# A change to a kernel

A Trainium2 kernel in Tile for eight cores. Each change is traced through the code before it is run; then its result is given, and at the end why.

## The inputs

From the reference program:

~~~python
D_MODEL = 2048
BATCH = 1
SEQ = 256
DEPTH = 2
N_META = 16
D_MIX = 2 * D_MODEL
EPS = 1e-6
POOL_WIDTH = D_MIX // 4
POOL_WINDOWS = (2, 4, 8, 16)
POOL_GROUP = POOL_WIDTH // 4
SSD_WIDTH = D_MIX // 2
SSD_HEADDIM = 64
SSD_HEADS = SSD_WIDTH // SSD_HEADDIM
SSD_GROUPS = 4
SSD_STATE = 128
SSD_CONV = 4
SSD_CHUNK = 128
SSD_CONV_DIM = SSD_WIDTH + 2 * SSD_GROUPS * SSD_STATE
ATTN_WIDTH = D_MIX // 4
ATTN_HEADDIM = 128
ATTN_HEADS = ATTN_WIDTH // ATTN_HEADDIM
ATTN_KV_HEADS = 2
IDX_HEADS = 16
IDX_HEADDIM = 64
INDEX_TOPK = 256
Q_BLOCK = 128
ROPE_THETA = 500000.0
ROPE_FRACTION = 4
SPLIT_SIZES = (POOL_WIDTH, POOL_WIDTH,
               SSD_WIDTH, SSD_CONV_DIM, SSD_HEADS,
               ATTN_HEADS * ATTN_HEADDIM,
               ATTN_KV_HEADS * ATTN_HEADDIM,
               ATTN_KV_HEADS * ATTN_HEADDIM,
               ATTN_WIDTH,
               IDX_HEADS * IDX_HEADDIM, IDX_HEADDIM, IDX_HEADS)
D_IN = sum(SPLIT_SIZES)
def setup_float32(seed: int = 0) -> dict:
    key = jax.random.key(0)
    ks = jax.random.split(key, 14)
    f = jnp.float32
    x = jax.random.normal(ks[0], (BATCH, SEQ, D_MODEL), f)
    meta_tokens = jax.random.normal(ks[1], (N_META, D_MODEL), f)
    pre_norm_w = 1.0 + 0.1 * jax.random.normal(ks[2], (DEPTH, D_MODEL), f)
    post_norm_w = 1.0 + 0.1 * jax.random.normal(ks[3], (DEPTH, D_MODEL), f)
    w_in = jax.random.normal(ks[4], (DEPTH, D_MODEL, D_IN), f) * D_MODEL ** -0.5
    pool_w = jax.random.normal(ks[5], (DEPTH, len(POOL_WINDOWS), POOL_GROUP, POOL_GROUP), f) * POOL_GROUP ** -0.5
    pool_scale = 1.0 + 0.1 * jax.random.normal(ks[6], (DEPTH, POOL_WIDTH), f)
    conv_w = jax.random.normal(ks[7], (DEPTH, SSD_CONV, SSD_CONV_DIM), f) * SSD_CONV ** -0.5
    conv_b = 0.01 * jax.random.normal(ks[8], (DEPTH, SSD_CONV_DIM), f)
    dt0 = jnp.exp(jax.random.uniform(ks[9], (DEPTH, SSD_HEADS), f)
                  * (math.log(0.1) - math.log(0.001)) + math.log(0.001))
    dt_bias = dt0 + jnp.log(-jnp.expm1(-dt0))
    a_log = jnp.log(jax.random.uniform(ks[10], (DEPTH, SSD_HEADS), f, minval=1.0, maxval=16.0))
    d_skip = 1.0 + 0.1 * jax.random.normal(ks[11], (DEPTH, SSD_HEADS), f)
    ssd_norm_w = 1.0 + 0.1 * jax.random.normal(ks[12], (DEPTH, SSD_WIDTH), f)
    w_out = jax.random.normal(ks[13], (DEPTH, D_MIX, D_MODEL), f) * D_MIX ** -0.5
    return {'x': x, 'meta_tokens': meta_tokens, 'pre_norm_w': pre_norm_w, 'post_norm_w': post_norm_w,
            'w_in': w_in, 'pool_w': pool_w, 'pool_scale': pool_scale, 'conv_w': conv_w, 'conv_b': conv_b,
            'dt_bias': dt_bias, 'a_log': a_log, 'd_skip': d_skip, 'ssd_norm_w': ssd_norm_w, 'w_out': w_out}
def setup_float32(seed=0):
    import zlib
    import numpy as np
    out = dict(_drawn_inputs(seed))
    spreads = {}
    factors = {'conv_b': 4.119}
    for name, (base, spread) in spreads.items():
        noise = np.random.default_rng([zlib.crc32(name.encode()), seed]).standard_normal(out[name].shape)
        drawn = base * np.exp(spread * noise) if base else spread * noise
        out[name] = __import__('jax').numpy.asarray(drawn.astype(out[name].dtype))
    for name, factor in factors.items():
        out[name] = (out[name] * factor).astype(out[name].dtype)
    return out
def setup_inputs():
    return {k: jnp.asarray(v).astype(jnp.bfloat16) for k, v in setup_float32(0).items()}
~~~

## The kernel

This version passes the check below. Parts that the changes do not touch are left out, as marked.

~~~python
import math
import numpy as np
import ml_dtypes
from concourse import mybir, bass
BF = mybir.dt.bfloat16
F32 = mybir.dt.float32
AF = mybir.ActivationFunctionType
OP = mybir.AluOpType
AX = mybir.AxisListType
G8 = [list(range(8))]
T = 272
TT = [(0, 128), (128, 128), (256, 16)]
D = 2048
NK = 16
NEG = -1.0e30
GONE = -3.0e38
# ... lines 17 to 27 left out
def _consts():
    t = np.arange(T)
    ident = np.eye(128, dtype=np.float32)
    ones = np.ones((128, 128), np.float32)
    pq = np.zeros((128, 128), np.float32)
# ... lines 33 to 40 left out
    dk = np.zeros((128, 128), np.float32)
    pk = np.zeros((128, 128), np.float32)
    for i in range(64):
        dk[i, i] = dk[i, 64 + i] = 1.0
    pk[:64, :64] = pi[:64, :64]
    pk[:64, 64:] = pi[:64, :64]
    delta = np.zeros((128, 34), np.float32)
# ... lines 48 to 57 left out
    def rope(rot, d, reps):
        half = rot // 2
        inv = np.power(np.float32(500000.0), -(np.arange(half, dtype=np.float32) * 2.0 / rot)).astype(np.float32)
        ang = t.astype(np.float32)[None, :] * inv[:, None]
        c = np.ones((d, T), np.float32)
        s = np.zeros((d, T), np.float32)
        c[:half] = np.cos(ang)
        c[half:rot] = np.cos(ang)
        s[:half] = np.sin(ang)
        s[half:rot] = np.sin(ang)
        return np.tile(c, (reps, 1)), np.tile(s, (reps, 1))
# ... lines 69 to 74 left out
    pcb = np.zeros((8, 128, 3 * T + 34), np.float32)
    pcf = np.zeros((8, 128, T + 128), np.float32)
# ... lines 77 to 90 left out
def kernel(tc, ins, outs):
# ... lines 92 to 106 left out
    with es:
        cpool = es.enter_context(tc.sbuf_pool(name="cpool", bufs=1))
        wpool = es.enter_context(tc.sbuf_pool(name="wpool", bufs=1))
        wk = es.enter_context(tc.sbuf_pool(name="wk", bufs=1))
# ... lines 111 to 114 left out
        def ps_mm(shape, dt=F32, name="pmm"):
            return psA.tile(shape, dt, name=name, tag="mm")
        def ps_ix(shape, dt=F32, name="pix"):
            return psI.tile(shape, dt, name=name, tag="ix")
        def ps_cv(shape, dt=F32, name="pcv"):
            return psC.tile(shape, dt, name=name, tag="cv")
        def ps_at(shape, dt=F32, name="pat"):
# ... lines 122 to 132 left out
        xpool = p0.enter_context(tc.sbuf_pool(name="xpool", bufs=1))
        paced = []
        def wdma(out_, in_, depth=3):
            i = nc.sync.dma_start(out=out_, in_=in_)
            if len(paced) >= depth:
                tc.add_manual_dep(i.ins, paced[-depth].ins.name,
                                  mybir.DependencyInfo(mybir.DependencyClass.Sync, mybir.DependencyReason.DATA), reason="pace")
# ... lines 140 to 145 stand in the diff
            nc.sync.dma_start(out=xt[0][16:128, cs], in_=ins["x"][0, 0:112, cs])
            if h == 0:
                nc.scalar.dma_start(out=idt[:], in_=id_d[:, :])
                nc.scalar.dma_start(out=pw0[:], in_=ins["pre_norm_w"][0].rearrange("(m p) -> m p", p=128))
            nc.scalar.dma_start(out=xt[0][0:16, cs], in_=ins["meta_tokens"][:, cs])
            nc.scalar.dma_start(out=xt[1][:, cs], in_=ins["x"][0, 112:240, cs])
            nc.sync.dma_start(out=xt[2][0:16, cs], in_=ins["x"][0, 240:256, cs])
        lnexp_set()
# ... lines 154 to 161 stand in the diff
        ident, ones, identf = idt[:], C("ones"), idtf[:]
        epst = cpool.tile([128, 1], F32, name="epst")
        nc.vector.memset(epst[:], EPS)
# ... lines 165 to 170 left out
        def load_w(l, name, segs, width, pieces=2):
            t = wpool.tile([128, NK, width], BF, name=f"w{l}_{name}", tag=f"w_{name}")
# ... lines 173 to 190 left out
        def load_params(l):
            q = nc.gpsimd
            pr = cpool.tile([50, 128], BF, name=f"p{l}_rows")
# ... lines 194 to 209 left out
        def prep_params(l):
            d = P[l]
            pt = ps_cv([128, 50], BF, name="ppar")
            nc.tensor.transpose(pt[:], d["rows"][:], ident[:50, :50])
            c = cpool.tile([128, 56], F32, name=f"p{l}_cols")
            nc.vector.tensor_copy(c[:, 0:50], pt[:])
            for i in range(2):
                for hh in range(2):
                    nc.vector.tensor_copy(c[hh * 64:hh * 64 + 64, 50 + i:51 + i], d["ab"][hh * 64:hh * 64 + 64, 8 + 2 * i + hh:9 + 2 * i + hh])
            d["prew"], d["postw"] = c[:, 0:16], c[:, 16:32]
            d["cw"] = [[c[:, 32 + 4 * i + k:33 + 4 * i + k] for k in range(4)] + [c[:, 44 + i:45 + i]] for i in range(3)]
            nc.vector.tensor_scalar(out=c[:, 52:55], in0=c[:, 44:47], scalar1=40.0, scalar2=None, op0=OP.add)
            d["cb40"] = [c[:, 52 + i:53 + i] for i in range(3)]
            d["sc"] = [c[:, 47 + i:48 + i] for i in range(5)]
            dg = cpool.tile([128, 3, 4, 128], BF, name=f"diag{l}", tag="diag")
            for i in (0, 1, 2):
                eng = nc.vector if l == 0 and i < 2 else nc.gpsimd
                for k in range(4):
                    eng.tensor_scalar(out=dg[:, i, k, :], in0=ident, scalar1=d["cw"][i][k], scalar2=None, op0=OP.mult)
            d["diag"] = dg
        def load_rest(l, after=None):
# ... lines 231 to 245 left out
        pcb = cpool.tile([128, 3 * T + 34], BF, name="pcb")
        pcf = cpool.tile([128, T + 128], F32, name="pcf")
# ... lines 248 to 253 left out
        def load_cols(l, nm):
            c0, n = {"iq": (sp * 128 + 9760, 128), "bc": (par * 512 + grp * 128 + 6144, 128), "pv": (sp * 128, 128),
# ... lines 256 to 271 left out
        Cq, Sq, Ci, Si = (cf[:, i * T:(i + 1) * T] for i in range(4))
        es.enter_context(tc.manual_schedule(engines={mybir.EngineType.PE, mybir.EngineType.DVE}))
        prewf = cpool.tile([128, NK], F32, name="prewf")
        pw_w = ps_mm([128, T], name="pwarm")
# ... lines 276 to 283 left out
        junk = xpool.tile([128, D], BF, name="junk")
        for i, (t0, n) in enumerate(TT):
            aord(nc.scalar.activation(junk[:n, :], xt[i][:n, :], AF.Square, accum_out=ss0[:n, i:i + 1]))
        for i, (t0, n) in enumerate(TT):
            aord(nc.scalar.activation(rs0[:n, i:i + 1], ss0[:n, i:i + 1], AF.Ln, bias=epst[:n], scale=1.0 / D))
            aord(nc.scalar.activation(rs0[:n, i:i + 1], rs0[:n, i:i + 1], AF.Exp, scale=-0.5))
        rsr = xpool.tile([128, 8, 34], F32, name="rsr0", tag="rsr")
        prr = ps_cv([128, T], name="prr")
        def first_rs():
            for i, (t0, n) in enumerate(TT):
                dr = xpool.tile([128, 128], F32, name=f"dr{i}")
                nc.vector.tensor_scalar(out=dr[:n, :n], in0=identf[:n, :n], scalar1=rs0[:n, i:i + 1], scalar2=None, op0=OP.mult)
                nc.tensor.matmul(prr[:, t0:t0 + n], lhsT=onesf[:n, :], rhs=dr[:n, :n], start=True, stop=True)
            nc.vector.tensor_copy(rsr[:].rearrange("p r f -> p (r f)"), prr[:])
# ... lines 298 to 304 stand in the diff
            for nm in ("z", "aq", "pg", "ag"):
                load_cols(0, nm)
            load_params(1)
            nc.sync.dma_start(out=xo[0][0:34, :], in_=ins["x"][0, bass.ds(34 * (sp * 7 // 8) + 18 * ((sp + 7) // 8), 34), :])
            nc.sync.dma_start(out=xo[0][34:50, :], in_=ins["meta_tokens"][:, :])
            load_rest(0)
        def load_next():
            load_small(1)
            for nm in ("iq", "bc", "pv", "x", "aq", "z", "pg", "ag"):
# ... lines 314 to 322 left out
        class Bg:
# ... lines 324 to 326 left out
            def gen(self):
                for nm, w, c0, evac in self.items:
                    ps = ps_mm([128, T], name="pproj")
# ... lines 330 to 343 left out
            def to(self, n):
                while self.n < n and self.step():
                    pass
# ... lines 347 to 350 left out
            def flush(self):
                if self.side is not None:
# ... lines 353 to 356 left out
        def sigmoid(src, bias40, nm):
            sg = wk.tile([128, T], F32, name=nm, tag="sg", bufs=2)
# ... lines 359 to 361 left out
            nc.scalar.activation(sg[:], sg[:], AF.Exp, scale=-1.0)
            return sg
        def warm(n):
# ... lines 365 to 370 stand in the diff
                urhs = lambda k: uT[:, k, :]
            else:
                urhs = lambda k: u_all[k // 8][:, :, (k % 8) * 34:(k % 8 + 1) * 34]
            rrow = rsr[:].rearrange("p r f -> p (r f)")
            p = P[l]
            Wl = W[l]
            TAGS = {"bcy_all": "big1", "osb_t": "big1", "orvp": "kv_all", "orv1": "yg", "orv2": "bcg", "ot0": "E0", "ot1": "E1", "ot2": "E2", "ot3": "E3", "hb": "ub", "sq": "sqt", "sq2": "sqt", "ysq": "sqt", "selb": "rp1", "rsg": "srs", "tp": "tp", "hp": "kv_all2", "ssr": "work0", "ss_all": "work1"}
# ... lines 378 to 413 stand in the diff
                hold["iq"] = ps
            def ev_x(i):
                def f(ps):
                    nc.vector.memset(xps[i][:, 0:3], 0.0)
# ... lines 418 to 424 stand in the diff
            def ev_gate(nm):
                def f(ps):
                    zr = wt([128, T], BF, nm + "r")
                    nc.vector.tensor_tensor(out=zr[:], in0=ps[:], in1=rrow, op=OP.mult)
                    hold[nm] = zr
                    hold[nm + "s"] = sigmoid(zr[:], c40[:], "sg" + nm)
                return f
            def ev_silu(outap, nm):
                def f(ps):
                    zr = wt([128, T], BF, nm)
                    nc.vector.tensor_tensor(out=zr[:], in0=ps[:], in1=rrow, op=OP.mult)
                    sg = sigmoid(zr[:], c40[:], "sg" + nm)
                    nc.gpsimd.tensor_tensor(out=outap, in0=zr[:], in1=sg[:], op=OP.mult)
                return f
            tiles = {"small": ("small", 0, ev_small), "iq": ("iq", 0, ev_iq), "bc": ("bc", 0, ev_x(2)), "pv": ("pv", 0, ev_pv),
                     "x0": ("x", 0, ev_x(0)), "x1": ("x", 128, ev_x(1)),
                     "z0": ("z", 0, ev_silu(zs[:, 0, :], "zr0")), "z1": ("z", 128, ev_silu(zs[:, 1, :], "zr1")), "aq": ("aq", 0, ev_aq),
                     "pg": ("pg", 0, ev_gate("pg")), "ag": ("ag", 0, ev_gate("ag"))}
            order = ["small", "iq", "bc", "pv", "x0", "x1"] if l else ["x0", "x1", "small", "iq", "bc", "pv"]
            order += ["z0", "z1", "aq", "pg", "ag"]
            bg = Bg([(nm,) + tiles[nm] for nm in order])
            end = {nm: 16 * (i + 1) for i, nm in enumerate(order)}
            S, I, B, V, X0, X1, AQ = (end[nm] for nm in ("small", "iq", "bc", "pv", "x0", "x1", "aq"))
            events = []
            def on(pos):
                def deco(f):
                    events.append((pos, len(events), f))
                    return f
                return deco
            chunks = [(0, 3), (3, 3), (6, 2)]
            Es, dws, rws, Ms, Pts = [], {}, [], [], []
            n_ = {}
# ... lines 457 to 474 stand in the diff
            @on(S + 10)
# ... lines 476 to 482 stand in the diff
                aord(nc.scalar.activation(dab[:], dtr[:], AF.Abs))
                aord(nc.scalar.activation(dab[:], dab[:], AF.Exp, scale=-1.0))
# ... lines 485 to 488 left out
            @on(S + 18)
            def _():
                dt = n_["dt"] = wt([128, 3, 4], F32, "dt")
                nc.vector.scalar_tensor_tensor(out=dt[:], in0=n_["dtr"][:], scalar=0.0, in1=n_["dab"][:], op0=OP.max, op1=OP.add)
                da = wt([128, 3, 4], F32, "da")
# ... lines 494 to 514 stand in the diff
                    o = (0, 272, 416)[i]
                    nc.scalar.activation(nd[:n, o:o + T - t0], pd[:n, t0:], AF.Relu, scale=-1.0, bias=ccol[:n, i, h:h + 1])
                nc.scalar.activation(E[:, 0:416], nd[:, 0:416], AF.Exp, scale=-1.0)
# ... lines 518 to 524 stand in the diff
                with tc.collective(replica_groups=G8, shared_outs=[qi_r[:]], sems=1, stream="b") as cc:
                    (rc,) = cc.sems
                    inc = cc.remote_dma_broadcast_einops(qi_r[:], qi[:], remote_sem=rc, rearrange="R p S f -> S p R f")
                    cc.wait_inc(rc, inc, acquire=[qi_r[:]])
                with tc.collective(replica_groups=G8, shared_outs=[kv_all[:]], sems=1, stream="a") as cc:
                    (rc,) = cc.sems
                    inc = cc.remote_dma_broadcast_einops(kv_all[:], smb[0:64, :], remote_sem=rc, repeat="R p f -> S p R f")
# ... lines 532 to 553 stand in the diff
                def _():
                    pc = ps_cv([128, T], name="pconv")
# ... lines 556 to 558 left out
                @on(c1)
                def _():
                    pc, sg = n_["pc", i]
                    nc.vector.scalar_tensor_tensor(out=outap, in0=pc[:], scalar=p["cw"][i][4], in1=sg[:], op0=OP.add, op1=OP.mult)
            conv(2, B + 6, B + 18, bcy[:, 0, :])
            conv(0, X0 + (10 if l else 24), X0 + (24 if l else 38), xs[:, 0, :])
            conv(1, X1 + (10 if l else 16), X1 + (24 if l else 30), xs[:, 1, :])
# ... lines 566 to 572 stand in the diff
                else:
                    nc.vector.tensor_scalar(out=rw[:m, :], in0=pr[:m, :], scalar1=0.0, scalar2=None, op0=OP.max)
                rws.append((rw, m, dws[h2, c]))
# ... lines 576 to 618 stand in the diff
                    (rc,) = cc.sems
                    inc = cc.remote_dma_broadcast_einops(bcy_all[:], bcy[:].rearrange("p a t -> p (a t)"), remote_sem=rc, repeat="R p f -> S p R f")
                    cc.wait_inc(rc, inc, acquire=[bcy_all[:]])
# ... lines 622 to 641 stand in the diff
                rope(n_["kT"][:], n_["kraw"][:], n_["kraw"][:], C("pq"), Cq, Sq, ps_at)
            if l == 0:
                on(I)(load_next)
                on(X1 + 90)(lambda: prep_params(1))
                on(X1 + 100)(own_residual)
            G = V + (36 if l else 30)
            @on(G)
            def _():
                bcg = n_["bcg"] = wt([128, 2, 2 * T], BF, "bcg")
                nc.vector.tensor_copy(bcg[:], n_["bcy_all"][:, bass.ds((vp // 2) * 2, 2), :])
            @on(G + 3)
            def _():
                bcg = n_["bcg"]
                Bt, Ct = bcg[:, 0, 0:T], bcg[:, 1, 0:T]
# ... lines 656 to 668 stand in the diff
                    Ms.append(M)
# ... lines 670 to 696 stand in the diff
                nc.scalar.activation(ysq[:, i, :], yg[:, i, :], AF.Square)
            for i in range(2):
                on(Q + 3 * i)(lambda i=i: ssd_out(i))
# ... lines 700 to 722 stand in the diff
                with tc.collective(replica_groups=G8, shared_outs=[mt_all[:]], sems=1, stream="a") as cc:
# ... lines 724 to 750 stand in the diff
            def _():
                for Pt, st, qn, kend in Pts:
                    nc.vector.reciprocal(st[:qn, 3:4], st[:qn, 2:3])
                    nc.vector.tensor_scalar(out=Pt[:qn, :kend], in0=Pt[:qn, :kend], scalar1=st[:qn, 3:4], scalar2=None, op0=OP.mult)
            @on(AQ + 25)
            def _():
# ... lines 757 to 767 stand in the diff
                pz = n_["pz"] = ps_cv([128, T], name="pz")
                for i in range(2):
                    nc.tensor.matmul(pz[:], lhsT=Wl["pw"][:, i, :], rhs=n_["bcg"][:, i, T:2 * T], start=i == 0, stop=i == 1)
# ... lines 771 to 777 stand in the diff
                zp = wt([128, T], BF, "pgs")
                nc.vector.scalar_tensor_tensor(out=zp[:], in0=n_["pz"][:], scalar=p["sc"][0], in1=hold["pg"][:], op0=OP.mult, op1=OP.mult)
                nc.vector.tensor_tensor(out=mix[:, 0, :], in0=zp[:], in1=hold["pgs"][:], op=OP.mult)
                for i in range(2):
                    nc.vector.scalar_tensor_tensor(out=mix[:, 1 + i, :], in0=yg[:, i, :], scalar=p["sc"][1 + i], in1=rsg[:], op0=OP.mult, op1=OP.mult)
            for pos, _i, f in sorted(events, key=lambda e: e[:2]):
                bg.to(pos)
                f()
# ... lines 786 to 792 stand in the diff
            for m in range(5):
                pre[m] = obank(m)
# ... lines 795 to 797 left out
            nc.vector.tensor_tensor(out=zo[:], in0=po_at[:], in1=hold["ag"][:], op=OP.mult)
            nc.vector.tensor_tensor(out=mix[:, 3, :], in0=zo[:], in1=hold["ags"][:], op=OP.mult)
# ... lines 800 to 803 left out
            t1 = wt([128, 16, 34], F32, "nt1")
# ... lines 805 to 817 left out
            for pc in range(4):
                for m4 in range(4):
                    m = pc * 4 + m4
                    if m in pre:
                        po_, k0 = pre[m], 3
                    else:
                        po_, k0 = obank(m), 0
# ... lines 825 to 832 left out
                with tc.collective(replica_groups=G8, shared_outs=[orv[pc]], sems=1, stream="ab"[pc % 2]) as cc:
                    (rc,) = cc.sems
                    inc = cc.remote_dma_broadcast_einops(orv[pc], osb_t[:, pc], remote_sem=rc, rearrange="R p S f -> S p R f")
                    cc.wait_inc(rc, inc, acquire=[orv[pc]])
# ... lines 837 to 858 left out
            if l == 0:
# ... lines 860 to 865 left out
                for h in range(2):
                    nc.vector.tensor_tensor(out=ub[:, h], in0=tp[:, H[h], :], in1=hp[:, H[h], :], op=OP.add)
                    with tc.collective(replica_groups=G8, shared_outs=[u_all[h][:]], sems=1, stream="ab"[h]) as cc:
                        (rc,) = cc.sems
                        inc = cc.remote_dma_broadcast_einops(u_all[h][:], ub[:, h].rearrange("p m f -> p (m f)"), remote_sem=rc, repeat="R p f -> S p R f")
                        cc.wait_inc(rc, inc, acquire=[u_all[h][:]])
# ... lines 872 to 883 left out
                with tc.collective(replica_groups=G8, shared_outs=[rsr[:]], sems=1, stream="a") as cc:
                    (rc,) = cc.sems
                    inc = cc.remote_dma_broadcast_einops(rsr[:], r2[:], remote_sem=rc, repeat="R p f -> S p R f")
                    cc.wait_inc(rc, inc, acquire=[rsr[:]])
            else:
# ... lines 889 to 899 left out
                for a in range(4):
# ... lines 901 to 908 left out
                    with tc.collective(replica_groups=G8, shared_outs=[oq[a]], sems=1, stream="ab"[a % 2]) as cc:
                        (rc,) = cc.sems
                        inc = cc.remote_dma_broadcast_einops(oq[a], ot[:], remote_sem=rc, repeat="R p f -> S p R f")
                        cc.wait_inc(rc, inc, acquire=[oq[a]])
# ... lines 913 to 915 left out
~~~

## The check

Each version is built for the chip and then run in the instruction-level simulator with its race detector on. The run must end, and the outputs must be finite and agree with the reference within bounds. A version can fail by a data race, a semaphore race, a deadlock, NaN or inf, wrong values, a read of memory that it has not written, or a refusal by the build. The simulator fills memory that was never written with NaN and refuses most reads of bytes that still belong to an earlier tile. Tile gives a tile its slot at its first write; tiles of one tag take their slots in the order in which the code first writes them, while other ready work may be reordered; a deadlock over slots is found when the kernel is built.

## Change 1, to the kernel above

~~~diff
--- before.py
+++ after.py
@@ -140,6 +140,9 @@
             paced.append(i)
         xt = [xpool.tile([128, D], BF, name=f"xt{i}", tag=f"xt{i}") for i in range(3)]
         idt = cpool.tile([128, 128], BF, name="idt")
+        wz = xpool.tile([128, T], BF, name="wz")
+        nc.vector.memset(wz[:], 0.0)
+        nc.vector.memset(xt[2][:], 0.0)
         pw0 = cpool.tile([16, 128], BF, name="pw0")
         for h in range(2):
             cs = slice(h * 1024, (h + 1) * 1024)
@@ -154,8 +157,6 @@
         idtf = cpool.tile([128, 128], F32, name="idtf")
         nc.scalar.dma_start(out=idtf[:], in_=idf_d[:, :])
         cb = cpool.tile([128, cb_np.shape[1]], BF, name="cb")
-        wz = xpool.tile([128, T], BF, name="wz")
-        nc.vector.memset(wz[:], 0.0)
         def C(n, w=None):
             o, k = off[n]
             return cb[:, o:o + (w or k)]
@@ -298,7 +299,7 @@
         def first_u(m):
             pt = ps_ix([128, T], BF, name="ptx")
             for i, (t0, n) in enumerate(TT):
-                nc.tensor.transpose(pt[:, t0:t0 + n], xt[i][:n, m * 128:(m + 1) * 128], ident[:n, :n])
+                nc.tensor.matmul(pt[:, t0:t0 + n], lhsT=xt[i][:, m * 128:(m + 1) * 128], rhs=ident[:, :n], is_transpose=True, start=True, stop=True)
             nc.vector.tensor_scalar(out=uT[:, m, :], in0=pt[:], scalar1=prewf[:, m:m + 1], scalar2=None, op0=OP.mult)
         def load_late():
             xo[0] = xpool.tile([128, D], BF, name="xo", tag="xt0")
@@ -365,6 +366,27 @@
             pw = ps_mm([128, T], name="pwarm")
             for _ in range(n):
                 nc.tensor.matmul(pw[:], lhsT=ident, rhs=cb[:, 0:T], start=True, stop=True)
+        def zp(shape, dt, name, z=None):
+            t = wk.tile(shape, dt, name=name)
+            if z is not None:
+                nc.gpsimd.memset(t[z], 0.0)
+            return t
+        ALL = slice(None)
+        smf = zp([128, 384], F32, "smf", ALL)
+        ik_all = zp([128, T], BF, "ik_all", ALL)
+        iw_r = zp([128, 8, 34], BF, "iw_r", ALL)
+        pvb = zp([128, 384], BF, "pvb", (ALL, slice(T, 384)))
+        ki2 = [zp([128, T], BF, "ki2a", slice(64, 128)), zp([128, T], BF, "ki2b", slice(0, 64))]
+        dw_p = zp([128, 6, 66], BF, "dw", ALL)
+        work_p = [zp([128, T], F32, f"work{i}", ALL if i else None) for i in range(2)]
+        selm = zp([128, 384], BF, "selm", ALL)
+        vraw = zp([128, 384], BF, "vraw", (ALL, slice(T, 384)))
+        xs_p = zp([128, 2 * T + 112], BF, "xs", (ALL, slice(2 * T, 2 * T + 112)))
+        M_p = [zp([128, 432], BF, f"M{h}", (ALL, slice(416, 432))) for h in range(4)]
+        xdt = zp([128, 3, 4, 128], BF, "xdt", ALL)
+        qT = zp([128, 384], BF, "qT", (ALL, slice(T, 384)))
+        maskT = zp([128, 3, 384], BF, "maskT", (ALL, ALL, slice(T, 384)))
+        Pt_p = [zp([128, T if q < 2 else 384], BF, f"Pt{q}", None if q < 2 else (ALL, slice(T, 384))) for q in range(3)]
         for l in range(2):
             cur[0] = l
             if l == 0:
@@ -378,36 +400,35 @@
             def wt(shape, dt, name):
                 return wk.tile(shape, dt, name=name, tag=TAGS.get(name, name))
             def rope(outap, x_, xb, perm, cc, s_, pst):
+                parts = [slice(0, 64), slice(64, 128)] if isinstance(outap, list) else [slice(0, 128)]
+                outs_ = outap if isinstance(outap, list) else [outap]
                 psw = pst([128, T], name="psw")
                 nc.tensor.matmul(psw[:], lhsT=perm, rhs=xb, start=True, stop=True)
                 t1 = wt([128, T], F32, "rp1")
                 t2 = wt([128, T], F32, "rp2")
                 nc.vector.tensor_tensor(out=t1[:], in0=x_, in1=cc, op=OP.mult)
                 nc.vector.tensor_tensor(out=t2[:], in0=psw[:], in1=s_, op=OP.mult)
-                return nc.vector.tensor_tensor(out=outap, in0=t1[:], in1=t2[:], op=OP.add)
+                for o_, q_ in zip(outs_, parts):
+                    i_ = nc.vector.tensor_tensor(out=o_, in0=t1[q_], in1=t2[q_], op=OP.add)
+                return i_
             smb = wt([128, T], BF, "smb")
-            smf = wt([128, 384], F32, "smf")
             crs = wt([128, T], F32, "crs")
             srs = wt([128, T], F32, "srs")
             iqb = wt([128, T], BF, "iqb")
             qi = wt([128, 8, 34], BF, "qi")
             kv_all = wt([64, 8, T], BF, "kv_all")
-            ik_all = wt([64, T], BF, "ik_all")
             qi_r = wt([128, 8, 34], BF, "qi_r")
-            iw_r = wt([2, 8, 34], BF, "iw_r")
             xps = [wt([128, T + 3], BF, f"xpad{i}") for i in range(3)]
-            pvb = wt([128, T], BF, "pvb")
             aqb = wt([128, T], BF, "aqb")
             zs = wt([128, 2, T], BF, "zs")
             hold = {}
             def ev_small(ps):
-                nc.vector.memset(smf[64:96, T:384], 0.0)
                 nc.vector.tensor_tensor(out=smb[:], in0=ps[:], in1=rrow, op=OP.mult)
-                with tc.collective(replica_groups=G8, shared_outs=[ik_all[:], iw_r[:]], sems=1, stream="a") as cc:
+                with tc.collective(replica_groups=G8, shared_outs=[ik_all[0:64, :], iw_r[0:2]], sems=1, stream="a") as cc:
                     (rc,) = cc.sems
-                    inc = cc.remote_dma_broadcast_einops(ik_all[:], smb[96:104, :], remote_sem=rc, repeat="R p f -> S (R p) f")
-                    inc += cc.remote_dma_broadcast_einops(iw_r[:], smb[104:106, :].rearrange("p (s f) -> p s f", s=8), remote_sem=rc, rearrange="R p S f -> S p R f")
-                    cc.wait_inc(rc, inc, acquire=[ik_all[:], iw_r[:]])
+                    inc = cc.remote_dma_broadcast_einops(ik_all[0:64, :], smb[96:104, :], remote_sem=rc, repeat="R p f -> S (R p) f")
+                    inc += cc.remote_dma_broadcast_einops(iw_r[0:2], smb[104:106, :].rearrange("p (s f) -> p s f", s=8), remote_sem=rc, rearrange="R p S f -> S p R f")
+                    cc.wait_inc(rc, inc, acquire=[ik_all[0:64, :], iw_r[0:2]])
                 nc.vector.tensor_tensor(out=smf[64:96, 0:T], in0=ps[64:96, :], in1=rrow[64:96, :], op=OP.mult)
             def ev_iq(ps):
                 nc.scalar.copy(iqb[:], ps[:])
@@ -418,7 +439,7 @@
                     nc.vector.tensor_tensor(out=xps[i][:, 3:], in0=ps[:], in1=rrow, op=OP.mult)
                 return f
             def ev_pv(ps):
-                nc.vector.tensor_tensor(out=pvb[:], in0=ps[:], in1=rrow, op=OP.mult)
+                nc.vector.tensor_tensor(out=pvb[:, :T], in0=ps[:], in1=rrow, op=OP.mult)
             def ev_aq(ps):
                 nc.scalar.copy(aqb[:], ps[:])
                 hold["aq"] = ps
@@ -457,18 +478,16 @@
             scale = 128.0 ** -0.5
             U = Ut
             bcy = wt([128, 2, T], BF, "bcy")
-            xs = wt([128, 2, T], BF, "xs")
+            xs = xs_p[:, 0:2 * T].rearrange("p (j t) -> p j t", j=2)
             if l == 0:
                 triangles()
                 for m in range(NK):
                     first_u(m)
-                    if m >= 12:
-                        bg.to((m - 11) * 3)
-                prep_params(0)
+                    nc.tensor.matmul(pw_w[:, 0:128], lhsT=wz[:, 0:128], rhs=wz[:, 0:128], start=True, stop=True)
                 load_late()
-                bg.to(14)
-                first_rs()
-            @on(16)
+                on(28)(first_rs)
+                on(30)(lambda: prep_params(0))
+            @on(S)
             def _():
                 nc.gpsimd.tensor_tensor(out=crs[:], in0=Cq, in1=rrow, op=OP.mult)
                 nc.gpsimd.tensor_tensor(out=srs[:], in0=Sq, in1=rrow, op=OP.mult)
@@ -476,7 +495,7 @@
             def _():
                 pdt = ps_cv([128, 3, 4], name="pdt")
                 for i in range(3):
-                    nc.tensor.matmul(pdt[:, i, :], lhsT=smf[64:68, i * 128:(i + 1) * 128], rhs=identf[64:68, 64:68], start=True, stop=True)
+                    nc.tensor.matmul(pdt[:, i, :], lhsT=smf[:, i * 128:(i + 1) * 128], rhs=identf[:, 64:68], start=True, stop=True)
                 dtr = wt([128, 3, 4], F32, "dtr")
                 nc.vector.tensor_tensor(out=dtr[:], in0=pdt[:], in1=p["ab"][:, 4:8].unsqueeze(1).broadcast_to([128, 3, 4]), op=OP.add)
                 dab = wt([128, 3, 4], F32, "dab")
@@ -494,21 +513,20 @@
                 nc.vector.scalar_tensor_tensor(out=da[:], in0=dt[:], scalar=-1.0, in1=n_["Aex"][:].unsqueeze(1).broadcast_to([128, 3, 4]), op0=OP.mult, op1=OP.mult)
                 n_["dab16"] = wt([128, 3, 4], BF, "dab16")
                 nc.vector.tensor_copy(n_["dab16"][:], da[:])
-            @on(S + 36)
+            @on(S + 26)
             def _():
                 ccol = n_["ccol"] = wt([128, 3, 4], F32, "ccol")
                 pcc = ps_cv([128, 3, 4], name="pcc")
                 for b, (s0, sn) in enumerate(TT):
                     for i in range(b + 1):
-                        n = TT[i][1]
-                        nc.tensor.matmul(pcc[:sn, b, :], lhsT=U[:n, i, s0:s0 + sn], rhs=n_["dab16"][:n, i, :], start=i == 0, stop=i == b)
+                        nc.tensor.matmul(pcc[:sn, b, :], lhsT=U[:, i, s0:s0 + sn], rhs=n_["dab16"][:, i, :], start=i == 0, stop=i == b)
                 nc.vector.tensor_copy(ccol[:, 0:2, :], pcc[:, 0:2, :])
                 nc.vector.tensor_copy(ccol[:16, 2, :], pcc[:16, 2, :])
             def decay(h):
                 ccol = n_["ccol"]
                 pd = ps_cv([128, T], name="pd")
                 for i, (t0, n) in enumerate(TT):
-                    nc.tensor.matmul(pd[:, t0:], lhsT=n_["dab16"][:n, i, h:h + 1].broadcast_to([n, 128]), rhs=U[:n, i, t0:], start=i == 0, stop=i == 2)
+                    nc.tensor.matmul(pd[:, t0:], lhsT=n_["dab16"][:, i, h:h + 1].broadcast_to([128, 128]), rhs=U[:, i, t0:], start=i == 0, stop=i == 2)
                 nd = wk.tile([128, 432], F32, name=f"nd{h}", tag="nd", bufs=2)
                 E = wt([128, 432], BF, f"E{h}")
                 for i, (t0, n) in enumerate(TT):
@@ -518,7 +536,7 @@
                 nc.scalar.activation(E[:16, 416:432], nd[:16, 416:432], AF.Exp, scale=-1.0)
                 Es.append(E)
             for h in range(4):
-                on(V + 14 + 4 * h)(lambda h=h: decay(h))
+                on(S + 28 + 4 * h)(lambda h=h: decay(h))
             @on(I + 6)
             def _():
                 rope(qi[:].rearrange("p s f -> p (s f)"), hold["iq"][:], iqb[:], C("pi"), Ci, Si, ps_ix)
@@ -532,22 +550,21 @@
                     cc.wait_inc(rc, inc, acquire=[kv_all[:]])
             @on(I + 20)
             def _():
-                ki2 = n_["ki2"] = wt([128, T], BF, "ki2")
                 pk1 = ps_ix([128, T], name="pk1")
-                nc.tensor.matmul(pk1[:], lhsT=C("dk")[:64], rhs=ik_all[:], start=True, stop=True)
-                ki_done = rope(ki2[:], pk1[:], ik_all[:], C("pk")[:64], Ci, Si, ps_ix)
+                nc.tensor.matmul(pk1[:], lhsT=C("dk"), rhs=ik_all[:], start=True, stop=True)
+                ki_done = rope([ki2[0][0:64], ki2[1][64:128]], pk1[:], ik_all[:], C("pk"), Ci, Si, ps_ix)
                 if l == 1:
                     load_rest(1, ki_done)
                 pw_ = ps_ix([128, 3, 2], name="pw_")
                 wcol = wt([128, 3, 2], F32, "wcol")
                 for c, (r0, nr) in enumerate(chunks):
-                    nc.tensor.matmul(pw_[:nr * 34, c, :], lhsT=iw_r[:, r0:r0 + nr, :].rearrange("p r f -> p (r f)"), rhs=ident[0:2, 0:2], start=True, stop=True)
+                    nc.tensor.matmul(pw_[:nr * 34, c, :], lhsT=iw_r[:, r0:r0 + nr, :].rearrange("p r f -> p (r f)"), rhs=ident[:, 0:2], start=True, stop=True)
                 nc.vector.tensor_copy(wcol[:102, 0:2, :], pw_[:102, 0:2, :])
                 nc.vector.tensor_copy(wcol[:68, 2, :], pw_[:68, 2, :])
                 for h2 in range(2):
                     for c, (r0, nr) in enumerate(chunks):
-                        dw = wt([128, 34], BF, f"dw{h2}{c}")
-                        nc.gpsimd.tensor_scalar(out=dw[:nr * 34, :], in0=C("delta")[:nr * 34, :], scalar1=wcol[:nr * 34, c, h2:h2 + 1], scalar2=None, op0=OP.mult)
+                        dw = dw_p[:, 3 * h2 + c, :]
+                        nc.gpsimd.tensor_scalar(out=dw[:nr * 34, 0:34], in0=C("delta")[:nr * 34, :], scalar1=wcol[:nr * 34, c, h2:h2 + 1], scalar2=None, op0=OP.mult)
                         dws[h2, c] = dw
             def conv(i, c0, c1, outap):
                 @on(c0)
@@ -566,7 +583,7 @@
             def score(h2, c, r0, nr):
                 m = nr * 34
                 pr = ps_ix([128, T], name="pr")
-                nc.tensor.matmul(pr[:m, :], lhsT=qi_r[h2 * 64:(h2 + 1) * 64, r0:r0 + nr, :].rearrange("p r f -> p (r f)"), rhs=n_["ki2"][h2 * 64:(h2 + 1) * 64, :], start=True, stop=True)
+                nc.tensor.matmul(pr[:m, :], lhsT=qi_r[:, r0:r0 + nr, :].rearrange("p r f -> p (r f)"), rhs=ki2[h2][:], start=True, stop=True)
                 rw = wt([128, T], BF, f"rw{h2}{c}")
                 if (h2 + c) % 2:
                     nc.scalar.activation(rw[:m, :], pr[:m, :], AF.Relu)
@@ -576,43 +593,40 @@
             for h2 in range(2):
                 for c, (r0, nr) in enumerate(chunks):
                     on(I + 28 + 2 * (3 * h2 + c))(lambda a=(h2, c, r0, nr): score(*a))
-            work = [wt([34, T], F32, f"work{i}") for i in range(2)]
+            work = [w_[:34, :] for w_ in work_p]
             m8 = [wt([34, 8], F32, f"m8{i}") for i in range(2)]
             selb = wt([34, T], F32, "selb")
-            selm = wt([34, 384], BF, "selm")
             def topk_steps():
                 for i in range(TOPK // 8):
                     a, b = work[i % 2], work[(i + 1) % 2]
-                    nc.vector.max(out=m8[i % 2][:], in_=a[:])
+                    nc.vector.max(out=m8[i % 2][:], in_=a)
                     yield 1
-                    nc.vector.match_replace(out=b[:], in_to_replace=m8[i % 2][:], in_values=a[:], imm_value=GONE)
+                    nc.vector.match_replace(out=b, in_to_replace=m8[i % 2][:], in_values=a, imm_value=GONE)
                     yield 1
-                nc.vector.tensor_scalar(out=selb[:], in0=work[0][:], scalar1=-2.0e38, scalar2=NEG, op0=OP.is_gt, op1=OP.mult)
+                nc.vector.tensor_scalar(out=selb[:], in0=work[0], scalar1=-2.0e38, scalar2=NEG, op0=OP.is_gt, op1=OP.mult)
                 yield 1
-                nc.vector.tensor_tensor(out=selm[:, :T], in0=selb[:], in1=pcf[:34, :T], op=OP.min)
+                nc.vector.tensor_tensor(out=selm[:34, :T], in0=selb[:], in1=pcf[:34, :T], op=OP.min)
                 yield 1
             @on(I + 42)
             def _():
-                psc = ps_ix([34, T], name="psc")
+                psc = ps_ix([66, T], name="psc")
                 for i, (rw, m, dw) in enumerate(rws):
                     nc.tensor.matmul(psc[:], lhsT=dw[:m, :], rhs=rw[:m, :], start=i == 0, stop=i == 5)
-                nc.vector.tensor_tensor(out=work[0][:], in0=psc[:], in1=pcf[:34, :T], op=OP.add)
-                nc.vector.memset(selm[:, T:], 0.0)
+                nc.vector.tensor_tensor(out=work[0], in0=psc[:34, :], in1=pcf[:34, :T], op=OP.add)
                 bg.side = topk_steps()
                 bg.every = 3 if l else 2
             @on(V + 5)
             def _():
                 pvt_ps = ps_cv([128, 3, 128], BF, name="pvt_ps")
                 pvt = n_["pvt"] = wt([128, 3, 128], BF, "pvt")
-                for i, (t0, n) in enumerate(TT):
-                    nc.tensor.transpose(pvt_ps[:n, i, :], pvb[:, t0:t0 + n], ident)
-                nc.scalar.copy(pvt[:, 0:2, :], pvt_ps[:, 0:2, :])
-                nc.scalar.copy(pvt[:16, 2, :], pvt_ps[:16, 2, :])
+                for i in range(3):
+                    nc.tensor.transpose(pvt_ps[:, i, :], pvb[:, i * 128:(i + 1) * 128], ident)
+                nc.scalar.copy(pvt[:], pvt_ps[:])
             @on(V + 11)
             def _():
                 py = ps_cv([128, T], name="py")
                 for i, (t0, n) in enumerate(TT):
-                    nc.tensor.matmul(py[:, t0:], lhsT=n_["pvt"][:n, i, :], rhs=pcb[:n, i * T + t0:(i + 1) * T], start=i == 0, stop=i == 2)
+                    nc.tensor.matmul(py[:, t0:], lhsT=n_["pvt"][:, i, :], rhs=pcb[:, i * T + t0:(i + 1) * T], start=i == 0, stop=i == 2)
                 nc.scalar.copy(bcy[:, 1, :], py[:])
                 bcy_all = n_["bcy_all"] = wt([128, 8, 2 * T], BF, "bcy_all")
                 with tc.collective(replica_groups=G8, shared_outs=[bcy_all[:]], sems=1, stream="b") as cc:
@@ -622,20 +636,18 @@
             @on(I + 52)
             def _():
                 kraw = n_["kraw"] = wt([128, T], BF, "kraw")
-                vraw = n_["vraw"] = wt([64, 2, T], BF, "vraw")
                 kv4 = (gp // 4) * 4
                 nc.gpsimd.tensor_copy(kraw[0:64, :], kv_all[:, bass.ds(kv4, 1), :].rearrange("p a t -> p (a t)"))
                 nc.gpsimd.tensor_copy(kraw[64:128, :], kv_all[:, bass.ds(kv4 + 1, 1), :].rearrange("p a t -> p (a t)"))
-                nc.gpsimd.tensor_copy(vraw[:], kv_all[:, bass.ds(kv4 + 2, 2), :])
+                nc.gpsimd.tensor_copy(vraw[0:64, :T], kv_all[:, bass.ds(kv4 + 2, 1), :].rearrange("p a t -> p (a t)"))
+                nc.gpsimd.tensor_copy(vraw[64:128, :T], kv_all[:, bass.ds(kv4 + 3, 1), :].rearrange("p a t -> p (a t)"))
             @on(I + 64)
             def _():
                 vt = n_["vt"] = wt([128, 3, 128], BF, "vt")
                 pv = ps_at([128, 3, 128], BF, name="pv")
-                for i, (t0, n) in enumerate(TT):
-                    for j in range(2):
-                        nc.tensor.transpose(pv[:n, i, j * 64:(j + 1) * 64], n_["vraw"][:, j, t0:t0 + n], ident[:64, :64])
-                nc.scalar.copy(vt[:, 0:2, :], pv[:, 0:2, :])
-                nc.scalar.copy(vt[:16, 2, :], pv[:16, 2, :])
+                for i in range(3):
+                    nc.tensor.transpose(pv[:, i, :], vraw[:, i * 128:(i + 1) * 128], ident)
+                nc.scalar.copy(vt[:], pv[:])
             @on(I + 70)
             def _():
                 n_["kT"] = wt([128, T], BF, "kT")
@@ -656,13 +668,13 @@
                 gps = ps_cv([128, 432], name="gps")
                 nc.tensor.matmul(gps[:, 0:272], lhsT=Bt[:, 0:128], rhs=Ct, start=True, stop=True)
                 nc.tensor.matmul(gps[:, 272:416], lhsT=Bt[:, 128:256], rhs=Ct[:, 128:272], start=True, stop=True)
-                nc.tensor.matmul(gps[:16, 416:432], lhsT=Bt[:, 256:272], rhs=Ct[:, 256:272], start=True, stop=True)
+                nc.tensor.matmul(gps[:, 416:432], lhsT=bcg[:, 0, 256:384], rhs=Ct[:, 256:272], start=True, stop=True)
                 gmk = wt([128, 432], BF, "gmk")
                 nc.vector.tensor_tensor(out=gmk[:, 0:272], in0=gps[:, 0:272], in1=Ut[:, 0, :], op=OP.mult)
                 nc.vector.tensor_tensor(out=gmk[:, 272:416], in0=gps[:, 272:416], in1=Ut[:, 1, 128:272], op=OP.mult)
                 nc.vector.tensor_tensor(out=gmk[:16, 416:432], in0=gps[:16, 416:432], in1=Ut[:16, 2, 256:272], op=OP.mult)
                 for h in range(4):
-                    M = wt([128, 432], BF, f"M{h}")
+                    M = M_p[h]
                     eng = nc.vector if h < 3 else nc.gpsimd
                     eng.tensor_tensor(out=M[:, 0:416], in0=Es[h][:, 0:416], in1=gmk[:, 0:416], op=OP.mult)
                     eng.tensor_tensor(out=M[:16, 416:432], in0=Es[h][:16, 416:432], in1=gmk[:16, 416:432], op=OP.mult)
@@ -670,27 +682,23 @@
             Q = max(G + 20, X1 + 36)
             @on(max(Q - 8, X1 + 28))
             def _():
-                xdt = n_["xdt"] = wt([128, 3, 256], BF, "xdt")
                 px = ps_cv([128, 3, 256], BF, name="px")
-                for i, (t0, n) in enumerate(TT):
+                for i in range(3):
                     for j in range(2):
-                        nc.tensor.transpose(px[:n, i, j * 128:(j + 1) * 128], xs[:, j, t0:t0 + n], ident)
-                for n, a, b in ((128, 0, 2), (16, 2, 3)):
-                    nc.vector.tensor_tensor(out=xdt[:n, a:b, :].rearrange("p i (h c) -> p (i h) c", h=4), in0=px[:n, a:b, :].rearrange("p i (h c) -> p (i h) c", h=4),
-                                            in1=n_["dt"][:n, a:b, :].rearrange("p i h -> p (i h)").unsqueeze(2).broadcast_to([n, 4 * (b - a), 64]), op=OP.mult)
+                        nc.tensor.transpose(px[:, i, j * 128:(j + 1) * 128], xs_p[:, j * T + i * 128:j * T + (i + 1) * 128], ident)
+                for hh in range(2):
+                    nc.vector.tensor_tensor(out=xdt[:, :, hh::2, hh * 64:hh * 64 + 64], in0=px[:].rearrange("p i (h c) -> p i h c", h=4)[:, :, hh::2, :],
+                                            in1=n_["dt"][:, :, hh::2].unsqueeze(3).broadcast_to([128, 3, 2, 64]), op=OP.mult)
             yg = wt([128, 2, T], F32, "yg")
             ysq = wt([128, 2, T], BF, "ysq")
             def ssd_out(i):
                 pyd = ps_cv([128, T], name="pyd")
-                xdt = n_["xdt"]
                 for hh in range(2):
                     h = 2 * i + hh
-                    o = pyd[hh * 64:(hh + 1) * 64, :]
                     M = Ms[h]
-                    c0 = h * 64
-                    nc.tensor.matmul(o, lhsT=xdt[:, 0, c0:c0 + 64], rhs=M[:, 0:272], start=True, stop=False)
-                    nc.tensor.matmul(o[:, 128:272], lhsT=xdt[:, 1, c0:c0 + 64], rhs=M[:, 272:416], start=False, stop=False)
-                    nc.tensor.matmul(o[:, 256:272], lhsT=xdt[:16, 2, c0:c0 + 64], rhs=M[:16, 416:432], start=False, stop=True)
+                    nc.tensor.matmul(pyd[:], lhsT=xdt[:, 0, h, :], rhs=M[:, 0:272], start=hh == 0, stop=False)
+                    nc.tensor.matmul(pyd[:, 128:272], lhsT=xdt[:, 1, h, :], rhs=M[:, 272:416], start=False, stop=False)
+                    nc.tensor.matmul(pyd[:, 256:272], lhsT=xdt[:, 2, h, :], rhs=M[:, 416:432], start=False, stop=hh == 1)
                 nc.vector.scalar_tensor_tensor(out=yg[:, i, :], in0=xs[:, i, :], scalar=p["sc"][3 + i], in1=pyd[:], op0=OP.mult, op1=OP.add)
             def ssd_gate(i):
                 nc.vector.tensor_tensor(out=yg[:, i, :], in0=yg[:, i, :], in1=zs[:, i, :], op=OP.mult)
@@ -700,23 +708,22 @@
                 on(Q + 5 + 3 * i)(lambda i=i: ssd_gate(i))
             @on(Q + 14)
             def _():
-                pss = ps_cv([1, T], name="pss")
+                pss = ps_cv([128, T], name="pss")
                 for i in range(2):
-                    nc.tensor.matmul(pss[:], lhsT=ones[:, 0:1], rhs=ysq[:, i, :], start=i == 0, stop=i == 1)
-                ssr = wt([1, T], F32, "ssr")
-                nc.vector.tensor_copy(ssr[:], pss[:])
-                ss_all = n_["ss_all"] = wt([8, T], F32, "ss_all")
-                with tc.collective(replica_groups=G8, shared_outs=[ss_all[:]], sems=1, stream="b") as cc:
+                    nc.tensor.matmul(pss[:], lhsT=ones, rhs=ysq[:, i, :], start=i == 0, stop=i == 1)
+                ssr, ss_all = work_p[0][0:1, :], work_p[1][0:8, :]
+                nc.vector.tensor_copy(ssr, pss[0:1, :])
+                with tc.collective(replica_groups=G8, shared_outs=[ss_all], sems=1, stream="b") as cc:
                     (rc,) = cc.sems
-                    inc = cc.remote_dma_broadcast_einops(ss_all[:], ssr[:], remote_sem=rc, repeat="R p f -> S (R p) f")
-                    cc.wait_inc(rc, inc, acquire=[ss_all[:]])
+                    inc = cc.remote_dma_broadcast_einops(ss_all, ssr, remote_sem=rc, repeat="R p f -> S (R p) f")
+                    cc.wait_inc(rc, inc, acquire=[ss_all])
             K = I + 42 + (54 if l else 36)
             @on(K)
             def _():
                 bg.flush()
-                pms = ps_ix([128, 3, 34], BF, name="pms")
+                pms = ps_ix([128, 3, 34], name="pms")
                 for i in range(3):
-                    nc.tensor.transpose(pms[:, i, :], selm[:, i * 128:(i + 1) * 128], ident[:34, :34])
+                    nc.tensor.matmul(pms[:, i, :], lhsT=selm[:, i * 128:(i + 1) * 128], rhs=ident[:, :34], start=True, stop=True)
                 mts = wt([128, 102], BF, "mts")
                 nc.vector.tensor_copy(mts[:], pms[:].rearrange("p a b -> p (a b)"))
                 mt_all = wt([128, 8, 102], BF, "mt_all")
@@ -724,27 +731,25 @@
                     (rc,) = cc.sems
                     inc = cc.remote_dma_broadcast_einops(mt_all[:], mts[:], remote_sem=rc, repeat="R p f -> S p R f")
                     cc.wait_inc(rc, inc, acquire=[mt_all[:]])
-                maskT = wt([128, 3, 8, 34], BF, "maskT")
-                nc.gpsimd.tensor_copy(maskT[:], mt_all[:].rearrange("p r (k j) -> p k r j", k=3))
-                n_["maskT"] = maskT[:].rearrange("p k r j -> p k (r j)")
+                nc.gpsimd.tensor_copy(maskT[:, :, 0:T].rearrange("p k (r j) -> p k r j", r=8), mt_all[:].rearrange("p r (k j) -> p k r j", k=3))
             PT = wt([128, 3, T], BF, "PT")
             @on(AQ + 4)
             def _():
-                n_["qT"] = wt([128, T], BF, "qT")
-                rope(n_["qT"][:], hold["aq"][:], aqb[:], C("pq"), crs[:], srs[:], ps_at)
+                rope(qT[:, :T], hold["aq"][:], aqb[:], C("pq"), crs[:], srs[:], ps_at)
             @on(AQ + 12)
             def _():
                 for qt, (q0, qn) in enumerate(TT):
                     kend = q0 + qn
                     pl = ps_ix([128, T], name="pl")
-                    nc.tensor.matmul(pl[:qn, :kend], lhsT=n_["qT"][:, q0:q0 + qn], rhs=n_["kT"][:, :kend], start=True, stop=False)
+                    nc.tensor.matmul(pl[:, :kend], lhsT=qT[:, q0:q0 + 128], rhs=n_["kT"][:, :kend], start=True, stop=False)
                     for kt in range(qt + 1):
                         k0, kn = TT[kt]
-                        nc.tensor.matmul(pl[:qn, k0:k0 + kn], lhsT=n_["maskT"][:kn, kt, q0:q0 + qn], rhs=ident[:kn, :kn], start=False, stop=kt == qt)
+                        nc.tensor.matmul(pl[:, k0:k0 + kn], lhsT=maskT[:, kt, q0:q0 + 128], rhs=ident[:, :kn], start=False, stop=kt == qt)
+                    qn = 128
                     st = wt([128, 4], F32, f"st{qt}")
                     nc.vector.tensor_reduce(out=st[:qn, 0:1], in_=pl[:qn, :kend], axis=AX.X, op=OP.max)
                     nc.vector.tensor_scalar(out=st[:qn, 1:2], in0=st[:qn, 0:1], scalar1=-scale, scalar2=None, op0=OP.mult)
-                    Pt = wt([128, T], BF, f"Pt{qt}")
+                    Pt = Pt_p[qt]
                     nc.scalar.activation(Pt[:qn, :kend], pl[:qn, :kend], AF.Exp, bias=st[:qn, 1:2], scale=scale, accum_out=st[:qn, 2:3])
                     Pts.append((Pt, st, qn, kend))
             @on(AQ + 20)
@@ -757,11 +762,10 @@
                 ptp = ps_at([128, 3, T], BF, name="ptp")
                 for qt, (q0, qn) in enumerate(TT):
                     for kt in range(qt + 1):
-                        k0, kn = TT[kt]
-                        nc.tensor.transpose(ptp[:kn, kt, q0:q0 + qn], Pts[qt][0][:qn, k0:k0 + kn], ident[:qn, :qn])
+                        nc.tensor.matmul(ptp[:, kt, q0:q0 + qn], lhsT=Pts[qt][0][:, kt * 128:(kt + 1) * 128], rhs=ident[:, :qn], is_transpose=True, start=True, stop=True)
                 nc.vector.tensor_copy(PT[:, 0, :], ptp[:, 0, :])
                 nc.vector.tensor_copy(PT[:, 1, 128:], ptp[:, 1, 128:])
-                nc.vector.tensor_copy(PT[:16, 2, 256:], ptp[:16, 2, 256:])
+                nc.vector.tensor_copy(PT[:, 2, 256:], ptp[:, 2, 256:])
             mix = wt([128, 4, T], BF, "mix")
             @on(AQ + 18)
             def _():
@@ -771,7 +775,7 @@
             @on(AQ + 27)
             def _():
                 prs = ps_cv([128, T], name="prs")
-                nc.tensor.matmul(prs[:], lhsT=pcf[:8, T:T + 128], rhs=n_["ss_all"][:], start=True, stop=True)
+                nc.tensor.matmul(prs[:], lhsT=pcf[:, T:T + 128], rhs=work_p[1][:], start=True, stop=True)
                 rsg = wt([128, T], F32, "rsg")
                 aord(nc.scalar.activation(rsg[:], prs[:], AF.Ln, bias=epst[:], scale=1.0 / 512))
                 aord(nc.scalar.activation(rsg[:], rsg[:], AF.Exp, scale=-0.5))
@@ -786,7 +790,7 @@
             bg.to(176)
             po_at = ps_at([128, T], name="po")
             for kt, (k0, kn) in enumerate(TT):
-                nc.tensor.matmul(po_at[:, k0:], lhsT=n_["vt"][:kn, kt, :], rhs=PT[:kn, kt, k0:], start=kt == 0, stop=kt == 2)
+                nc.tensor.matmul(po_at[:, k0:], lhsT=n_["vt"][:, kt, :], rhs=PT[:, kt, k0:], start=kt == 0, stop=kt == 2)
             def obank(m):
                 return (ps_mm if m % 5 in (0, 2) else ps_ix)([128, T], name="pout")
             pre = {}
~~~

### Trace

1. Hunks in order.
 - `wz` and its memset move up; all of `xt[2]` is zeroed before its DMAs.
 - `first_u` uses matmul with `is_transpose=True` on 128 rows.
 - `zp` makes persistent, zero-padded `wk` tiles (`smf`, `ik_all`, `iw_r`, `pvb`, `ki2`, `dw_p`, `work_p`, `selm`, `vraw`, `xs_p`, `M_p`, `xdt`, `qT`, `maskT`, `Pt_p`).
 - `rope` accepts a list of outputs; the collectives use slices `ik_all[0:64]` and `iw_r[0:2]`.
 - The prologue loses `bg.to((m - 11) * 3)` and `bg.to(14)`; `first_rs` goes to event 28, `prep_params(0)` to event 30, and `crs`/`srs` from 16 to `S`.
 - `ccol` goes to S+26, `decay` to S+28+4h.
 - Contractions over 2, 8, 16, 34, 64 rows become 128 wide: pdt, pcc, pd, pk1, pw_, pr, py, pv, px, pyd, pms, pl, ptp, prs, po. `psc` gets 66 rows and `pss` 128.

2. `first_u`, last block: n=16, lhsT `xt[2][:, m*128:(m+1)*128]`, rhs `ident[:, :16]`. Output is [128,16] at columns 256:272, bf16 like its input. Rows 16:128 come from `nc.vector.memset(xt[2][:], 0.0)`, traced before the DMA into rows 0:16, so the overlap is ordered. Closed.

3. Positions for l=0: x0 ends at 16, x1 32, small 48, iq 64, bc 80, pv 96, z0 112, z1 128, aq 144, pg 160, ag 176. For l=1: small 16, iq 32, bc 48, pv 64, x0 80, x1 96, the rest alike.

4. `rsr` is allocated before the layer loop, and its only printed write before layer 0's tail is in `first_rs`: `nc.vector.tensor_copy(rsr[:]..., prr[:])`. Its readers go through `rrow`. Which reader comes first in the new order? The loop does `bg.to(pos); f()` over sorted events. The first printed l=0 event is 28, so `bg.to(28)` runs before `first_rs`.

5. `bg.to(28)` steps through all 16 matmuls of x0 and 12 of x1. The x0 item carries `ev_x(0)`, which issues `nc.vector.tensor_tensor(out=xps[i][:, 3:], in0=ps[:], in1=rrow, op=OP.mult)`. Can that evacuation lag past step 28? The body of `gen` is left out, but its consumers bound the lag. AQ+4 reads `hold["aq"]`, set only in `ev_aq`; V+5 transposes `pvb`, written in `ev_pv`. Hence an item is evacuated within about 4 steps of its end, so x0 by about step 20 unless an unseen line treats x0 specially. The old code ran `bg.to(14)` and then `first_rs()`, just under 16, which fits an evacuation at 16.

6. Does anything order that read after the write? Tile derives dependencies from traced order, so a read traced at step 16 to 20 cannot depend on a copy traced at 28. DVE is also under `manual_schedule`, so its order follows the code. The xpool bytes of `rsr` have no printed earlier write. The multiply for x0 therefore reads an unwritten tile. The `crs` event, also a reader of `rrow`, did move to `S`=48, after 28; the x0 evacuation did not move.

7. `prep_params(0)` at 30: the first user of `p` is conv 0 at X0+24=40. Closed by 30 < 40.

8. Decay: `dab16` is written at S+18, `ccol` at S+26, and decay runs at S+28 to S+40. `Es` is consumed at G+3 (129 for l=0, 103 for l=1), later than 88 and 56. The 128-row reads of `U[:, 2, ...]` need zeros in rows 16:128; `triangles` is left out, so this cannot be settled.

9. pdt: `smf` is zero outside rows 64:96 and beyond column T; `identf[:, 64:68]` selects rows 64:68. Same values as before.

10. Indexer: `dk` and `pk` come from `np.zeros` with only rows below 64 filled, and `ik_all` rows 64:128 are zeroed. `ki2[0]` holds rows 0:64 and `ki2[1]` rows 64:128, the other halves zero, so a 128-row contraction gives each head alone. `dw` columns 34:66 are zero; psc is [66,272] and only `psc[:34]` is used.

11. SSD: `xs_p` has 656 columns. j=1, i=2 reads 528:656, padded at 544:656; j=0, i=2 reads 256:384, taking 112 columns of the second half. Those finite extra rows meet `M_p` columns 416:432, zeroed in rows 16:128. `xdt` puts head h in half h%2 and zeros elsewhere, so the two heads of a pair accumulate into one bank under one `start=hh == 0`. `bcg[:, 0, 256:384]` lies inside 544 columns, and only `gps[:16]` is used.

12. Norm: `work_p[1]` rows 8:34 hold finite top-k leftovers down to -3e38, rows 34:128 zeros. The last top-k step is issued by K (142 and 128), before Q+14 (160 and 146). Selector rows 8:128 of `pcf` start from `np.zeros`; the filling lines are left out.

13. Attention: `qT`, `maskT`, `vraw`, `pvb` and `Pt2` are padded to 384 with zeros. Query rows 16:128 of block 2 have logits 0, sum 272, and stay finite; `ident[:, :16]` discards them. `selm` rows 34:128 are zero, so `ident[:, :34]` reproduces the transpose. Banks: px 1536 B, ptp 1632 B, gps 1728 B, each under the 2 KiB bank the Trainium skill gives.

14. Pool growth is a few KiB in `wk`, from `xdt` (+1536 B), `maskT` (+672 B), `ki2` (+544 B) and several 224 B pads. The total cannot be formed from the printed lines.

15. Ranking: the padding holds where it is visible. The moved `first_rs` leaves layer 0's x0 evacuation reading `rsr` before any write, on every schedule, since the traced order itself is reversed. It is met early, ahead of everything in steps 8 to 13. The forecast is a read of never-written memory; the remaining doubt is an unseen special delay for x0 in `Bg.gen`.

Verdict before the run: it reads memory that it has not written, or goes out of bounds (chance of passing: 27 in 100).

### Result

The version read memory that it had not written, or went out of bounds.

~~~text
concourse.bass_interp.WorkerFailure: Worker process crashed during simulation: 1 (exit code 1), 2 (exit code 1), 3 (exit code 1), 4 (exit code 1), 5 (exit code 1), 6 (exit code 1), 7 (exit code 1), 8 (exit code 1)
Worker 1 raised RuntimeError: Attempt to read data for sbuf tensor rsr0_236 (id: 33) accessed memory that's uninitialized
(The other workers' errors are in this exception's `raised`, and on stderr.)
~~~

## Trying a fix

Steps 4 to 6 found this fault: the message's `rsr0_236`, read on all eight workers, is the tile that `ev_x(0)` reads through `rrow` before `on(28)(first_rs)` writes it. The repair must trace `first_rs` before x0 ends at 16; position 14 restores the old `bg.to(14)` order while keeping it an event.

~~~diff
--- before.py
+++ after.py
@@ -486,5 +486,5 @@
                     nc.tensor.matmul(pw_w[:, 0:128], lhsT=wz[:, 0:128], rhs=wz[:, 0:128], start=True, stop=True)
                 load_late()
-                on(28)(first_rs)
+                on(14)(first_rs)
                 on(30)(lambda: prep_params(0))
             @on(S)
~~~

`bg.to(14)` leaves two x0 matmuls undone, so `first_rs` writes all 272 columns of `rsr` before the first evacuation is traced. It needs only `rs0` and constants, and no space is added. `prep_params(0)` at 30 still precedes conv 0 at 40. The remaining doubt is a second fault hidden by this one: rows 16:128 of `U[:, 2, :]`, or other operands widened to 128 rows whose filling is left out. Chance of passing: 77 in 100.

The patched version passed the check.

The pass bears the cause out: the only line that differs moves the write of `rsr` before the stream finishes x0, and the read of unwritten memory is gone. No chip ran it. The patch cures the fault and keeps `first_rs` an event, but gives up its delay to 28. The "must" of the try is too strict: the write has only to be traced before x0's evacuation, so that evacuation could have been deferred instead. The cause says "read on all eight workers", but the message shows the `rsr0_236` error for Worker 1 only. The pass also closes the doubt over `U[:, 2, :]` for the check.

## Why change 1 failed

The rule comes from the code and the message: a tile's first write must be traced before any read of it, because Tile orders accesses as traced. Before the change, the straight-line `bg.to(14)` and `first_rs()` kept this order, since x0 could not be evacuated with two of its matmuls outstanding. A chip would be harmed by the failing version too: it would scale x0 by whatever bytes lie in the tile.

The trace in hindsight. The forecast was right. Steps 4 to 6 decided it, and they hold.

Step 1 is wrong in details that decide nothing. Its list of contractions that become 128 wide includes px, whose transposes of `xs[:, j, t0:t0 + n]` already contracted over 128 rows and only gain output rows. It omits 4 from the row counts, which is what pdt's `smf[64:68, ...]` had. It also calls every `zp` tile zero-padded, although `work_p[0]`, `Pt_p[0]` and `Pt_p[1]` get no memset.

Step 5 rested on the left-out body of `Bg.gen`, bounding the lag by the consumers at AQ+4 and V+5. The failing run, and the pass with only the position of `first_rs` changed, settle the doubt of step 15: no special delay kept x0's evacuation behind position 28. Steps 8, 12 and 14 left `triangles`, the filling of `pcf` and the pool total open. The patched version keeps those lines, and its pass settles them for the build and the simulator only. No second fault showed.

To carry over. When a tile's only producer is moved from straight-line code into a position-ordered event, list the readers that the background stream issues while advancing to that position, not only the readers in other events.
